# A change to a kernel

A Trainium2 kernel in raw Bass. Each change is traced through the code before it is run; then its result is given, and at the end why.

## The inputs

From the reference program:

~~~python
D_MODEL = 1024
BATCH = 1
SEQ = 256
DEPTH = 1
GRID_W = 64
CTX_LEN = 256
NORM_EPS = 1e-6
N_MOD = 6
NA_HEADS = 16
NA_HEAD_DIM = 64
NA_WIDTH = NA_HEADS * NA_HEAD_DIM
NA_KH = 8
NA_KW = 16
ROPE_BASE = 10000.0
SSD_WIDTH = 2 * D_MODEL
SSD_HEAD_DIM = 64
SSD_HEADS = SSD_WIDTH // SSD_HEAD_DIM
SSD_GROUPS = 4
SSD_STATE = 128
SSD_CONV = 5
SSD_CHUNK = 128
SSD_XBC = SSD_WIDTH + 2 * SSD_GROUPS * SSD_STATE
N_EXPERTS = 16
EXPERT_FF = 2048
EC_CAPACITY_FACTOR = 2
IN_COLS = 3 * NA_WIDTH + SSD_WIDTH + SSD_XBC + 2 * SSD_HEADS + 2 * D_MODEL
DEPTH_2 = 2
HEAD_DIM = 64
A_HEADS = 4
A_VDIM = 2 * HEAD_DIM
B_HEADS = 8
B_BRANCHES = ((128, 1), (512, 4), (2048, 16))
B_BLOCK = 128
C_HEADS = 16
C_Q_RANK = 384
C_KV_RANK = 256
C_NOPE = 64
C_ROPE = 32
C_VDIM = 64
C_SCALE = (C_NOPE + C_ROPE) ** -0.5
IDX_HEADS = 8
IDX_DIM = 64
IDX_ROPE = 32
TOPK_MAX = 256
Q_BLOCK = 128
D_FF = 4 * D_MODEL
PLE_DIM = 256
ROPE_THETA = 10000.0
EPS = 1e-6
N_EVEN = (DEPTH_2 + 1) // 2
F32 = jnp.float32
def setup_inputs(seed=0):
    out = dict(first_inputs(seed))
    for name, value in second_inputs(seed + 1).items():
        if name != "x":
            out[name + "_2"] = value
    return out
def setup_inputs(seed=0):
    import zlib
    import numpy as np
    out = dict(_drawn_inputs(seed))
    spreads = {}
    factors = {'norm_post_ffn': 3.268,
     'na_rpb': 7.136,
     'ssd_d_skip': 4.442,
     'g_cq_2': 2.743,
     'g_ckv_2': 5.435}
    for name, (base, spread) in spreads.items():
        noise = np.random.default_rng([zlib.crc32(name.encode()), seed]).standard_normal(out[name].shape)
        drawn = base * np.exp(spread * noise) if base else spread * noise
        out[name] = jnp.asarray(drawn.astype(out[name].dtype))
    for name, factor in factors.items():
        out[name] = (out[name] * factor).astype(out[name].dtype)
    return out
~~~

## The kernel

This version passes the check below. Parts that the changes do not touch are left out, as marked.

~~~python
from contextlib import ExitStack
import numpy as np
import concourse.bass as bass
from concourse import mybir
F32 = mybir.dt.float32
F32R = mybir.dt.float32r
ALU = mybir.AluOpType
ACT = mybir.ActivationFunctionType
AX = mybir.AxisListType
P = 128
L = 256
TT = L // P
D = 1024
KT = D // P
EPS = 1e-6
NEG = -1e30
# ... lines 17 to 24 left out
NE, FF, CAP = 16, 2048, 32
# ... lines 26 to 33 left out
ADA_FIRST, ADA_SET = 4, 4
# ... lines 35 to 97 left out
def layouts(v):
# ... lines 99 to 127 left out
    bias = np.where(ok[None], a["na_rpb"][0][:, dr, dc], f(NEG)).astype(f)
# ... lines 129 to 163 left out
def build(nc, d, out):
    es = ExitStack()
    with es:
        def sb(name, shape, dt=F32):
            return es.enter_context(nc.sbuf_tensor(name, shape, dt))
        def sem(name):
            return es.enter_context(nc.semaphore(name))
# ... lines 171 to 189 left out
        router = sb("router", [P, KT, NE])
# ... lines 191 to 197 left out
        small = sb("small", [P, 64])
        epsc = sb("epsc", [P, 1])
        bank = [es.enter_context(nc.psum_tensor(f"bank{i}", [P, 512], F32)) for i in range(8)]
# ... lines 201 to 208 left out
        ident, ones = cm("ident"), cm("ones")
# ... lines 210 to 231 left out
        dve_step, act_step, pool_step = sem("dve_step"), sem("act_step"), sem("pool_step")
        grow_in, grow_loaded = sem("grow_in"), sem("grow_loaded")
# ... lines 234 to 238 left out
        post_squared, post_gained, post_std, x_done, norm_std, norm_done, turn_ready, hn_made = (sem(n) for n in (
# ... lines 240 to 247 left out
            def link(ins):
                counts[id(s)] = counts.get(id(s), 0) + 1
                ins.then_inc(s, 1)
                eng.wait_ge(s, counts[id(s)])
# ... lines 252 to 407 left out
        def feat_groups(pe, name, blocks, rows, t0, t1, first, n_groups, ready=None):
# ... lines 409 to 482 left out
        MERGE, EXPERTS, ATTENTION, MLP, PLE, LATENT = range(6)
        POSTED, NORMED = [0, 1, 2, 3, 5, 6], [0, 1, 2, 4, 5]
        x_halves = [[xres[:, t, 512 * h:512 * h + 512] for h in range(2)] for t in range(TT)]
        hn = work[:, 0:KT * L].rearrange("p (k l) -> p k l", k=KT)
        xnm = work[:, KT * L:KT * L + TT * D].rearrange("p (t n) -> p t n", t=TT)
# ... lines 488 to 490 left out
        def root_of_rows(act, halves, junk, c, done, squared=None, first=0):
            link = stepper(act, act_step)
            for h, (ready, n, src) in enumerate(halves):
# ... lines 494 to 500 left out
                if h == 0:
                    link(act.activation(small[:, c + 2:c + 3], small[:, c:c + 1], ACT.Identity, bias=epsc[:, :], scale=1.0 / D))
            act.activation(small[:, c + 3:c + 4], small[:, c + 1:c + 2], ACT.Sqrt, bias=small[:, c + 2:c + 3], scale=1.0 / D).then_inc(done, 1)
        def norm_act(act, end, t):
            root_of_rows(act, [(x_done, 4 * end + 2 * t + h + 1, x_halves[t][h]) for h in range(2)],
                         [xnm[:, t, 512 * h:512 * h + 512] for h in range(2)], 48 + 8 * t, norm_std)
        def norm_dve(dve, end, t):
# ... lines 508 to 510 left out
            dve.wait_ge(norm_std, 2 * NORMED.index(end) + t + 1)
            link(dve.reciprocal(small[:, c:c + 1], small[:, c - 1:c]))
            for h in range(2):
                dve.tensor_scalar(xnm[:, t, 512 * h:512 * h + 512], x_halves[t][h], small[:, c:c + 1], None, ALU.mult).then_inc(norm_done, 1)
# ... lines 515 to 523 left out
                    wait_turned(pe, end, 3 + k // 4)
            return ready
        def wait_turned(pe, end, n):
# ... lines 527 to 533 stand in the diff
                    pe.wait_ge(x_done, 4 * end + 2 * t + j + 1)
                    src = xres[:, t, :]
                for k in range(4):
                    last = pe.transpose(turn_bank(end, t, j)[:, k * P:(k + 1) * P], src[:, (4 * j + k) * P:(4 * j + k + 1) * P], ident)
                last.then_inc(turn_ready, 1)
        def turned_tile(dve, end, t, mul=None, parts=False, lower=None):
            link = stepper(dve, dve_step)
            lower = hn_lo if lower is None else lower
            for j in range(2):
                dve.wait_ge(turn_ready, 4 * end + 2 * t + j + 1)
                dst = hn[:, 4 * j:4 * j + 4, t * P:(t + 1) * P]
                src = turn_bank(end, t, j)[:, :].rearrange("p (k q) -> p k q", k=4)
                if mul is None and parts:
                    hi, lo = (x[:, 4 * j:4 * j + 4, t * P:(t + 1) * P] for x in (hn_hi, gate_lo))
                    link(dve.tensor_copy(hi, src))
                    dve.tensor_tensor(lo, src, hi, ALU.subtract).then_inc(hn_made, 1)
# ... lines 550 to 581 left out
        def gained(dve, end, tmp, t, h):
            dve.wait_ge(post_squared, 4 * POSTED.index(end) + 2 * t + h + 1)
            dve.tensor_tensor(tmp[:, 2 * t + h, :], bank[4 + 2 * t + h][:, :], grow[:, 512 * h:512 * h + 512], ALU.mult).then_inc(post_gained, 1)
        def residual(dve, end, tmp, t):
            link = stepper(dve, dve_step)
            c = 36 + 8 * t
            dve.wait_ge(post_std, 2 * POSTED.index(end) + t + 1)
            link(dve.reciprocal(small[:, c:c + 1], small[:, c - 1:c]))
            dve.wait_ge(post_gained, 4 * POSTED.index(end) + 2 * t + 2)
            for h in range(2):
                x = x_halves[t][h]
                dve.scalar_tensor_tensor(x, tmp[:, 2 * t + h, :], small[:, c:c + 1], x, ALU.mult, ALU.add).then_inc(x_done, 1)
        def close_dve(dve, end, tmp, mul=None, parts=False, together=False, before_last=None):
# ... lines 595 to 629 left out
        whole_made, upper_made = sem("whole_made"), sem("upper_made")
        x_taken, ctx_taken, x_made, ctx_made = sem("x_taken"), sem("ctx_taken"), sem("x_made"), sem("ctx_made")
        mul1_ready, first_halves = sem("mul1_ready"), sem("first_halves")
        def first_root(act, i):
            act.wait_ge(sq_done, 2 * i + 2)
            act.activation(small[:, 8 + 2 * i:10 + 2 * i], small[:, 2 * i:2 * i + 2], ACT.Sqrt, bias=epsc[:, :], scale=1.0 / D).then_inc(std_done, 1)
        def first_norm(dve, i, src, xn):
# ... lines 637 to 639 left out
            for t in range(TT):
                dve.tensor_scalar(xn[:, t, :], src[:, t, :], small[:, 16 + 2 * i + t:17 + 2 * i + t], None, ALU.mult).then_inc(xn_done, 1)
# ... lines 642 to 647 left out
        def upper_rows(act, i, k):
            act.activation(hT_hi[:, k, i * L:(i + 1) * L], (xT, cT)[i][:, k, :], ACT.Identity,
                           bias=(mod, modc)[i][:, k:k + 1], scale=mul1[:, i, k:k + 1]).then_inc(upper_made, 1)
        def whole_rows(dve, i, k):
            dve.tensor_scalar((x_whole, c_whole)[i][:, k, :], (xT, cT)[i][:, k, :], mul1[:, i, k:k + 1],
                              (mod, modc)[i][:, k:k + 1], ALU.mult, ALU.add).then_inc(whole_made, 1)
        def lower_rows(eng, i, k, made):
            eng.wait_ge(whole_made, KT * i + k + 1)
            eng.wait_ge(upper_made, KT * i + k + 1)
            eng.tensor_tensor(hT_lo[:, k, i * L:(i + 1) * L], (x_whole, c_whole)[i][:, k, :], hT_hi[:, k, i * L:(i + 1) * L],
                              ALU.subtract).then_inc(made, 1)
# ... lines 659 to 698 left out
        def ada_set(pe, i, b, row=0):
            wait_chunk(pe, f"ada{i}")
            w = slot(f"ada{i}")
            left = 2 * (ADA_SET - 1 - row)
# ... lines 703 to 782 left out
        router_sum = small[:, 0:NE]
# ... lines 784 to 787 left out
        def grow_pe(pe, i, gdiag):
            pe.wait_ge(gdiag_ready, 2 * i + 2)
            for h in range(2):
                pe.matmul(bank[4 + h][:, :], ones, gdiag[:, 4 * h:4 * h + 4, :], start=True, stop=True).then_inc(grow_ready, 1)
# ... lines 792 to 893 left out
        def att_dve(dve, A, after, lam_of=None, between={}):
            link = stepper(dve, dve_step)
            n = A.units * A.parts
            def bias(i):
# ... lines 898 to 958 left out
        def head_values(A, v, PT, heads, causal, first, store, banks=(4, 5)):
# ... lines 960 to 1017 left out
        def first_queries(pe):
            x = [t[:, :, 0:L] for t in hT]
            def add(w, b, k, i, first=False, last=False):
                return pe.matmul(bank[b][:, 0:L], w[:, k, b % 2 * P:b % 2 * P + P], x[i][:, k, :], start=first, stop=last,
                                 skip_group_check=True)
# ... lines 1023 to 1293 left out
        sp = work[:, dt_at:dt_at + 6 * 256].rearrange("p (i t h) -> p i t h", i=6, t=4)
# ... lines 1295 to 1301 left out
        (dt_rest, dt_table, dt_ready, acs_at_ready, acs_done, dt_made, at_done, ctxw_done,
         sums_out) = (sem(n) for n in (
            "dt_rest", "dt_table", "dt_ready", "acs_at_ready", "acs_done", "dt_made", "at_done",
            "ctxw_done", "sums_out"))
        (pad_zero, conv_done, conv_silu, xt_ready, xt_done, xw_done, h0_ready, h0_done, yoff_ready, yoff_done, cb_ready,
         cb_done, seg_lowered, seg_exp, seg_done, y_ready, y_gated, y_sq, y_tot, y_std, y_norm) = (sem(n) for n in (
# ... lines 1308 to 1310 left out
        abc_in = [sem(f"abc_in{i}") for i in range(2)]
# ... lines 1312 to 1326 left out
        gdiag4 = r4.take(KT, P)
        merged = sem("merged")
        o_gates_y_rounded, o_y_made = sem("o_gates_y_rounded"), sem("o_y_made")
        oT_hi, oT_lo = parts_in_work("oT_hi", [P, KT, L], r4.at), parts_in_work("oT_lo", [P, KT, L], AFTER_H)
        r4.take(KT * L)
# ... lines 1332 to 1338 stand in the diff
            name, i, t1 = ((f"xs{g}", b, 2 * L), (f"b{g}", 0, 2 * L), (f"c{g}", 0, L))[max(0, b - GB + 1)]
            feat_groups(pe, name, i, hT, 0, t1, GROUP[f"xs{g}"] + b, 1)
        dtT = kT_halves[0].rearrange("p b l -> p (b l)")[0:2 * SSD_HEADS, 0:2 * L]
# ... lines 1342 to 1347 left out
        def dt_rows_act(act):
            act.wait_ge(dt_made, 1)
            act.copy(dtT, bank[5][0:2 * SSD_HEADS, 0:2 * L]).then_inc(dt_table, 1)
        def dt_rows_turn(pe):
            pe.wait_ge(dt_table, 1)
            for i in range(4):
                last = pe.transpose(bank[5][:, 64 * i:64 * i + 64], dtT[:, i * P:(i + 1) * P], ident[0:2 * SSD_HEADS, 0:2 * SSD_HEADS])
            last.then_inc(gemm_ready, 1)
        def dt_sums(pe):
            pe.wait_ge(dt_ready, 1)
            F, B = slice(0, 32), slice(32, 64)
            def total(col, terms):
                for i, (m, tile, cols) in enumerate(terms):
                    r = pe.matmul(bank[4][:, col:col + 32], m, av[:, tile, cols], start=i == 0, stop=i == len(terms) - 1)
# ... lines 1362 to 1364 left out
            total(32, [(ge, 0, B), (ones, 1, B)])
# ... lines 1366 to 1370 left out
            total(224, [(lt, 3, B), (ones, 2, B)]).then_inc(acs_at_ready, 1)
# ... lines 1372 to 1376 left out
        def dt_exp_act(act):
            act.activation(nega, heads[:, 0:64], ACT.Exp).then_inc(dt_table, 1)
            act.wait_ge(dt_rest, 1)
            act.activation(sp[:, 2], sp[:, 1], ACT.Exp).then_inc(dt_table, 1)
        def dt_log_act(act):
            act.wait_ge(dt_rest, 2)
            act.activation(sp[:, 4], sp[:, 3], ACT.Ln).then_inc(dt_table, 1)
        def sums_act(act):
# ... lines 1385 to 1387 left out
            act.activation(eacs, b[:, 0:128].rearrange("p (t h) -> p t h", t=TT), ACT.Exp).then_inc(ctxw_done, 1)
            act.activation(wctx, b[:, 128:256].rearrange("p (t h) -> p t h", t=TT), ACT.Exp).then_inc(ctxw_done, 1)
        dt_x, dt_na, dt_e, dt_u, dt_ln, dt_t = (sp[:, i] for i in range(6))
        def dt_exponents_dve(dve):
# ... lines 1392 to 1394 left out
            dve.tensor_tensor(dt_x, ps, heads[:, 64:128].unsqueeze(1).broadcast_to([P, 4, 64]), ALU.add).then_inc(gemm_freed, 1)
            dve.wait_ge(gemm_freed, n + 1)
            dve.scalar_tensor_tensor(dt_na, dt_x, -1.0, dt_x, ALU.mult, ALU.min).then_inc(dt_rest, 1)
        def dt_quotients_dve(dve):
            link = stepper(dve, dve_step)
            dve.wait_ge(dt_table, 3)
            dve.tensor_scalar(dt_u, dt_e, 1.0, None, ALU.add).then_inc(dt_rest, 1)
# ... lines 1402 to 1429 left out
        def ssd_pool(pool):
# ... lines 1431 to 1434 left out
            for name in units:
                if SPLIT[SPLIT.index(name) - 1].startswith("z"):
                    pool.wait_ge(lo_made, SPLIT.index(name))
# ... lines 1438 to 1444 left out
        def pair_product(pe, g, blk):
# ... lines 1446 to 1450 left out
            for t in range(TT):
                pe.matmul(o[:, t * P:(t + 1) * P], yoff[:, t, blk * P:(blk + 1) * P], ident, start=t == 0, stop=False,
                          skip_group_check=True)
# ... lines 1454 to 1705 left out
        def ssd_dve(dve):
# ... lines 1707 to 1728 left out
            def split_z(g, u):
                dve.wait_ge(lo_made, SPLIT.index(f"z{g}_{u}"))
# ... lines 1731 to 1835 left out
            normalise(g)
            dve.wait_ge(o_gates_y_rounded, 1)
            dve.tensor_tensor(oT_lo[:, :, :], oT, oT_hi[:, :, :], ALU.subtract).then_inc(o_y_made, 1)
# ... lines 1839 to 1856 stand in the diff
            feat_groups(pe, "na", 0, (oT_hi, oT_lo), 0, L, GROUP["na"], 8)
            grow_pe(pe, 0, gdiag4)
# ... lines 1859 to 1874 left out
            pe.wait_ge(grow_in, 2)
            rows_product3(pe, "out", (uT_hi, uT_lo), lambda pe: turn_tile(pe, MERGE, 0), merged)
            logits(pe, 0)
        MERGE_UNITS = [n for n in SPLIT if n.startswith(("na_", "ssd_", "out"))][3:]
        def merge_act(act):
# ... lines 1880 to 1882 left out
            for i in range(2):
                h = slice(8 * i, 8 * i + 8)
                act.wait_ge(y_norm, 8 * i + 8)
                act.copy(yT_hi[:, h, :], yT[:, h, :]).then_inc(o_gates_y_rounded, 1)
            act.activation(gT[:, 8:16, :], gT[:, 8:16, :], ACT.Sigmoid).then_inc(o_gates_y_rounded, 1)
            for name in MERGE_UNITS:
# ... lines 1889 to 1903 stand in the diff
            def split_next():
                split_lower(dve, next(merge_splits))
            for i in range(2):
                h = slice(8 * i, 8 * i + 8)
                dve.wait_ge(o_gates_y_rounded, i + 3)
                dve.tensor_tensor(yT_lo[:, h, :], yT[:, h, :], yT_hi[:, h, :], ALU.subtract).then_inc(o_y_made, 1)
# ... lines 1910 to 1918 left out
            for i in range(8):
# ... lines 1920 to 1923 left out
                link(dve.tensor_tensor(uT[:, i, :], uT[:, i, :], ut[:, i % 2, :], ALU.add))
                link(dve.tensor_copy(uT_hi[:, i, :], uT[:, i, :]))
                dve.tensor_tensor(uT_lo[:, i, :], uT[:, i, :], uT_hi[:, i, :], ALU.subtract).then_inc(merged, 1)
# ... lines 1927 to 1933 left out
            for h in range(2):
                gained(dve, MERGE, tmp4, 0, h)
            residual(dve, MERGE, tmp4, 0)
            norm_dve(dve, MERGE, 0)
# ... lines 1938 to 1943 stand in the diff
        pick5 = parts_in_work("pick5", [P, TT, NE, CAP], 0)
        r5 = Region(SPARE_AT[0])
# ... lines 1946 to 1953 left out
        pg = r5.take(2, 2, L)
        assert r5.at >= GDIAG_AT + KT * P
        aff = r5.take(TT, NE)
        affT = r5.take(L)
        left = r5.take(L)
        top = r5.take(4, 8)
        place = r5.take(3, L)
        code = r5.take(TT, NE)
        xn_hi, xn_lo = parts_in_work("xn_hi", [P, TT, D], r5.at), parts_in_work("xn_lo", [P, TT, D], KT * L)
# ... lines 1963 to 1966 left out
        (logits_ready, aff_max, aff_exp, aff_done, aff_code_turned, place_pick_ready, gather_ready, gather_read,
         pgt_ready, pgt_done, pgate_done, pg_zeroed, xn_rounded, xn_split) = (sem(n) for n in (
             "logits_ready", "aff_max", "aff_exp", "aff_done", "aff_code_turned", "place_pick_ready",
             "gather_ready", "gather_read", "pgt_ready", "pgt_done", "pgate_done", "pg_zeroed", "xn_rounded", "xn_split"))
        (expert_used, gate_ready, up_ready, down_ready, xg_staged, pg_staged, gate_acted, hid_done, hid_turned, hid_copied,
         yo_done, scattered) = (sem(n) for n in (
             "expert_used", "gate_ready", "up_ready", "down_ready", "xg_staged", "pg_staged", "gate_acted", "hid_done",
# ... lines 1974 to 2013 stand in the diff
            for k in range(first, last):
                n, b = KT * half + k, bank[2 + k % 2][:, 0:HALF * CAP]
                if n >= 2:
# ... lines 2017 to 2024 stand in the diff
        def gathered(dve, half):
            for k in range(KT):
                dve.wait_ge(gather_ready, KT * half + k + 1)
                dve.tensor_scalar(xgT[:, HALF * (1 - half):HALF * (2 - half), k, :],
                                  bank[2 + k % 2][:, 0:HALF * CAP].rearrange("p (e c) -> p e c", e=HALF),
                                  mul2[:, k:k + 1], mod[:, 24 + k:25 + k], ALU.mult, ALU.add).then_inc(gather_read, 1)
        def turn_gates(pe):
            for g in range(8):
                if g >= 2:
                    pe.wait_ge(pgt_done, g - 1)
                for i in range(4):
                    e, t = 2 * g + i // 2, i % 2
                    pe.wait_ge(pgate_done, 2 * e + t + 1)
                    last = pe.transpose(bank[g % 2][:, i * P:(i + 1) * P], pick_g[:, (2 * e + t) % NE], ident)
                last.then_inc(pgt_ready, 1)
        def route_pool(pool):
            pool.wait_ge(grow_ready, 2)
            grow_pool_in(pool, 1, gdiag4)
            pool.wait_ge(rows_ready, ROWS["out"] + 4)
            pool.memset(pg, 0.0).then_inc(pg_zeroed, 1)
# ... lines 2045 to 2051 stand in the diff
                    pool.wait_ge(pgt_ready, (i - NE) // 4 + 1)
                pool.tensor_tensor(pick_g[:, i % NE], pick5[:, t, e, :].unsqueeze(1).broadcast_to([P, 4, CAP]),
                                   aff[:, t, e:e + 1].unsqueeze(2).broadcast_to([P, 4, CAP]), ALU.mult).then_inc(pgate_done, 1)
        def route_dve(dve):
# ... lines 2056 to 2080 stand in the diff
            for r in range(CAP // 8):
# ... lines 2082 to 2092 stand in the diff
                    dve.tensor_tensor(pick5[:, t, experts], code[:, t, experts].unsqueeze(2).broadcast_to([P, HALF, CAP]),
                                      numbers.unsqueeze(1).broadcast_to([P, HALF, CAP]), ALU.is_equal).then_inc(place_pick_ready, 1)
            picks(0)
# ... lines 2096 to 2098 left out
        more = work[:, MORE_AT:MORE_AT + MORE * SLOT].rearrange("p (s n) -> p s n", s=MORE)
        spare = [work[:, at:at + SLOT] for at in SPARE_AT]
        more_full = [sem(f"more_full{i}") for i in range(MORE)]
# ... lines 2102 to 2109 stand in the diff
            return FIRST_PLACE[:k].count(FIRST_PLACE[k]) if first else k // PLACES
        def expert_place(s):
            return (None, s) if s < MORE else ((FE + s - MORE) % SLOTS, None)
        def expert_full(first, k):
            if first and k in SPARE_CHUNKS:
                return spare_full[SPARE_CHUNKS.index(k)]
# ... lines 2116 to 2125 left out
        def expert_memory(first, k):
            if first and k in SPARE_CHUNKS:
                return spare[SPARE_CHUNKS.index(k)]
# ... lines 2129 to 2132 left out
        def expert_pe(pe, e, e2):
# ... lines 2134 to 2137 left out
            for which, ready in ((0, gate_ready), (1, up_ready)):
# ... lines 2139 to 2142 left out
                for c in range(4):
# ... lines 2144 to 2148 left out
                    for k2 in range(2):
                        for n in range(4):
                            last = pe.matmul(bank[which][32 * n:32 * n + 32, :], rows[:, 2 * c + k2, :],
# ... lines 2152 to 2159 stand in the diff
            pe.wait_ge(hid_done, e + 2)
            for b in range(4):
                last = pe.transpose(bank[2][:, b * P:(b + 1) * P], hid[:, e2, b * P:(b + 1) * P], ident)
# ... lines 2163 to 2165 left out
            for n in range(4):
# ... lines 2167 to 2169 left out
                for b in range(4):
                    for half in range(2):
                        q = 2 * half + b % 2
                        last = pe.matmul(bank[3][32 * q:32 * q + 32, :], hidT[:, e2, b * P + 32 * n:b * P + 32 * n + 32],
                                         w[:, b, 512 * half:512 * half + 512], start=n == 0 and b < 2,
                                         stop=n == 3 and b >= 2, tile_position=(0, 32 * q))
                last.then_inc(expert_used if n < 3 else down_ready, 1)
                if first and n == 1:
                    turn_gates(pe)
# ... lines 2179 to 2189 stand in the diff
            with pe.Fori(1, NE // 2) as i:
                for e2 in range(2):
                    expert_pe(pe, 2 * i + e2, e2)
        def expert_act(act, e, e2):
# ... lines 2194 to 2196 left out
            act.copy(hidT[:, e2, :], bank[2][:, :]).then_inc(hid_copied, 1)
# ... lines 2198 to 2200 left out
            act.copy(yo[:, e2, :], bank[3][:, :]).then_inc(yo_done, 1)
# ... lines 2202 to 2211 left out
        def expert_dve(dve, e, e2, at):
            dve.wait_ge(scattered, 4 * e + 4)
            dve.tensor_scalar(xg[:, e2], xgT[:, bass.ds(e + at, 1)].rearrange("p e k c -> p (e k) c"), 1.0, None, ALU.mult).then_inc(xg_staged, 1)
            for half in range(2):
                p0 = 64 * half
                dve.tensor_scalar(pg[p0:p0 + 64, e2, half, :], PgT[p0:p0 + 64, bass.ds(e, 1), :].rearrange("p e l -> p (e l)"),
# ... lines 2218 to 2221 left out
        def experts_dve(dve):
            dve.sem_inc(hid_done, 1)
            dve.sem_inc(scattered, 8)
# ... lines 2225 to 2235 left out
        def expert_dve_first(dve, e):
            dve.wait_ge(scattered, 4 * e + 4)
# ... lines 2238 to 2240 left out
            else:
                dve.tensor_scalar(xg[:, e], xgT[:, HALF + e], 1.0, None, ALU.mult).then_inc(xg_staged, 1)
            dve.wait_ge(gate_acted, e + 2)
# ... lines 2244 to 2249 stand in the diff
        tab_in, pT_in = sem("tab_in"), sem("pT_in")
        hid_crossed, hid_squared, hid_rounded, hid_made = sem("hid_crossed"), sem("hid_squared"), sem("hid_rounded"), sem("hid_made")
        HID = AFTER_N + KT * L
# ... lines 2253 to 2259 left out
        tmpm = xnm.rearrange("p t (h n) -> p (t h) n", h=2)
# ... lines 2261 to 2283 left out
        def take_ple(act, l, i):
            t, h = i // 2, i % 2
            act.wait_ge(pp_ready, 4 * l + i + 1)
            act.copy(ppl[:, t, 512 * h:512 * h + 512], ple_bank(i)[:, :]).then_inc(pp_taken, 1)
# ... lines 2288 to 2328 left out
        def mlp_act(act, l):
            units = units_of(l)
            split_upper(act, units[SPLIT_EARLY])
            def round_hid(m):
                act.wait_ge(hid_squared, 2 * UPS * l + m + 1)
                act.copy(hid_hi[:, m, :], hid_s[:, m % HID_BUFS, :]).then_inc(hid_rounded, 1)
            for i in range(UPS):
                for m in (2 * i, 2 * i + 1):
# ... lines 2337 to 2340 left out
                    act.copy(hid_s[:, m % HID_BUFS, :], bank[n % 4][:, L:2 * L]).then_inc(hid_crossed, 1)
# ... lines 2342 to 2355 left out
        def mlp_dve(dve, l):
            units = units_of(l)
            dve.wait_ge(lo_made, SPLIT.index(units[SPLIT_EARLY]))
            split_lower(dve, units[SPLIT_EARLY])
            def lower_hid(m):
                dve.wait_ge(hid_rounded, 2 * UPS * l + m + 1)
                dve.tensor_tensor(hid_lo[:, m, :], hid_s[:, m % HID_BUFS, :], hid_hi[:, m, :], ALU.subtract).then_inc(hid_made, 1)
            for i in range(UPS):
                for m in (2 * i, 2 * i + 1):
# ... lines 2365 to 2367 left out
                    dve.tensor_tensor(s, s, bank[n % 4][:, 0:L], ALU.add).then_inc(gemm_freed, 1)
# ... lines 2369 to 2503 left out
        def ab_proj_dve(dve):
# ... lines 2505 to 2520 left out
            for i in range(2):
                dve.tensor_tensor_reduce(out=oA[:, i, 0:HD], in0=hv[:, 2 * i, :], in1=hv[:, 2 * i + 1, :], scale=1.0, scalar=0.0,
                                         op0=ALU.mult, op1=ALU.add, accum_out=lam[:, i:i + 1]).then_inc(lam_sub_sum, 1)
# ... lines 2524 to 2566 left out
        def ab_att_act(act):
# ... lines 2568 to 2572 left out
            act.activation(sub[:, 1, :], sub[:, 0, :], ACT.Sqrt, bias=epsc[:, :], scale=1.0 / P).then_inc(lam_sub_root, 1)
# ... lines 2574 to 2576 left out
        def ab_att_dve(dve):
# ... lines 2578 to 2585 left out
            dve.tensor_reduce(sub[:, 0, :], oA2, AX.X, ALU.add).then_inc(lam_sub_sum, 1)
# ... lines 2587 to 2623 left out
        q_rotated, sel_done = sem("q_rotated"), sem("sel_done")
        (c_std, c_norm, c_rot, ct_ready, ct_out, ix_ready, ix_relu, ix_added) = (sem(n) for n in (
             "c_std", "c_norm", "c_rot", "ct_ready", "ct_out", "ix_ready", "ix_relu", "ix_added"))
        AC = Attention(2 * C_HEADS, 1, lambda u: causal_w(unit(u)[1]), lambda u: bsel[:, unit(u)[1], 0:causal_w(unit(u)[1])], C_SCALE, lambda i: s_c[:, i % SOFT, :], pr_c,
                       lambda u: PT_c[:, head_of(u) % 3, 0:unit(u)[1] + 1, unit(u)[1] * P:unit(u)[1] * P + P], (3, 6), (1, 2, 7, 0))
        AC.together = 1
        AC.values_first = counted["values"]
# ... lines 2631 to 2637 stand in the diff
        def turned_latent_input(dve, t):
            turned_tile(dve, PLE, t, pc("mix_pre2", 8, 8), True, cin_lo)
        def c_pe(pe):
# ... lines 2641 to 2730 left out
        def c_act(act):
# ... lines 2732 to 2739 left out
            def round_latent(i):
                act.wait_ge(ct_ready, i + 1)
                gain = pc("cq", i) if i < 3 else pc("ckv", i - 3)
                act.activation(latT_hi[:, i, :], latent_bank(i)[:, 0:L], ACT.Copy, scale=gain).then_inc(lat_rounded, 1)
            for i, (c, t) in enumerate(((1, 0), (0, 0), (0, 1), (1, 1))):
# ... lines 2745 to 2747 left out
                act.copy(cct[:, t, 512 * c:512 * c + w], bank[n % 4][:, 0:w]).then_inc(gemm_freed, 1)
# ... lines 2749 to 2801 left out
        def c_dve(dve):
            link = stepper(dve, dve_step)
            def turned_block(i):
                b = latent_bank(i)
                dve.wait_ge(ct_ready, i + 1)
                if i < 5:
                    gain = pc("cq", i) if i < 3 else pc("ckv", i - 3)
                    dve.wait_ge(lat_rounded, ROUNDED_ROWS + i + 1)
# ... lines 2810 to 2862 left out
            for qt in range(TT):
                w = causal_w(qt)
                a, m = acc[:, qt, 0:w], mask_of(0, qt)
                for h in range(IDX_HEADS):
                    n = IDX_HEADS * qt + h
                    dve.wait_ge(ix_relu, n + 1)
                    dve.scalar_tensor_tensor(a, relu[:, n % 2, 0:w], wi[:, qt, h:h + 1], m if h == 0 else a, ALU.mult, ALU.add).then_inc(ix_added, 1)
# ... lines 2870 to 2879 left out
            dve.wait_ge(lo_made, SPLIT.index("uq_3"))
# ... lines 2881 to 2885 left out
        out_in = sem("out_in")
        block = es.enter_context(nc.Block())
        @block.sync
        def _(sp):
            sp.dma_start(cc, d["cc"]).then_inc(first_in, 16)
            sp.dma_start(ident, d["cst"][:, 0:P]).then_inc(first_in, 16)
            def load(c):
                src, kt, n, _ = chunks[c]
                if c >= SLOTS and chunks[c - SLOTS] is not None:
                    sp.wait_ge(*chunks[c - SLOTS][3])
                sp.dma_start(ring[:, c % SLOTS, 0:kt * n], src).then_inc(slot_full[c % SLOTS], 16)
            for c in range(FE):
                load(c)
                if c == ADA_FIRST - 1:
                    sp.dma_start(pcol[:, :], d["pcol"]).then_inc(pcol_in, 16)
                elif c == CHUNK["q0_0"]:
                    sp.dma_start(ctx, d["ctx"].rearrange("(t p) n -> p t n", p=P)).then_inc(ctx_in, 16)
                    sp.dma_start(cst[:, P:NCST], d["cst"][:, P:NCST]).then_inc(tables_in, 16)
                elif c == CHUNK["q0_1"]:
                    sp.dma_start(tab_na, d["tab"][:, 0:4, :]).then_inc(tables_in, 16)
                    sp.dma_start(heads[:, :], d["heads"].partition_broadcast(P).rearrange("q o n -> q (o n)")).then_inc(tables_in, 16)
                    sp.dma_start(tokt[:, :, :, :], d["tokt"]).then_inc(tables_in, 16)
                    sp.dma_start(router[:, :, :], d["w_router"].rearrange("(t p) n -> p t n", p=P)).then_inc(tables_in, 16)
# ... lines 2909 to 2912 left out
            def expert_left(k, e):
                which, c = k // 4, k % 4
                if c == 3:
                    return (gate_ready, up_ready, down_ready)[which], e + 1
                return expert_used, e * 9 + (3 * which + c + 1)
            def load_first_expert():
                sources = list(expert_sources(0))
                def bring(k):
                    sp.dma_start(expert_memory(True, k), sources[k]).then_inc(expert_full(True, k)[0], 16)
                sp.wait_ge(gemm_ready, GROUP["ssd"] + 8)
# ... lines 2923 to 2937 stand in the diff
                    if k >= PLACES:
                        sp.wait_ge(*expert_left(k - PLACES, e))
                    else:
                        sp.wait_ge(*expert_left(12 - PLACES + k, e - 1))
                    sp.dma_start(expert_memory(False, k), src).then_inc(expert_full(False, k)[0], 16)
            load_first_expert()
            with sp.Fori(1, NE) as e:
                load_expert(e)
            after = FE + EXPERT_KEPT * NE
            for c in range(after, len(chunks)):
                if c < after + SLOTS:
                    sp.wait_ge(*expert_left(12 - SLOTS + c - after, NE - 1))
                load(c)
            for t, h, done in ((0, slice(0, D), 2), (1, slice(0, 512), 3), (1, slice(512, D), 4)):
                sp.wait_ge(x_done, 4 * 7 + done)
                sp.dma_start(out[0, t * P:(t + 1) * P, h], xres[:, t, h]).then_inc(out_in, 16)
            sp.wait_ge(out_in, 48)
# ... lines 2955 to 3065 left out
~~~

## The check

Each version is built for the chip and then run in the instruction-level simulator with its race detector on. The run must end, and the outputs must be finite and agree with the reference within bounds. A version can fail by a data race, a semaphore race, a deadlock, NaN or inf, wrong values, a read of memory that it has not written, or a refusal by the build. The simulator fills memory that was never written with NaN and refuses most reads of bytes that still belong to an earlier tile.

## Change 1, to the kernel above

~~~diff
--- before.py
+++ after.py
@@ -527,7 +527,7 @@
             pe.wait_ge(hn_made, 4 * (end - 1) + n)
         def turn_tile(pe, end, t):
             for j in range(2):
-                if end in NORMED:
+                if end in NORMED and (end, t) != (MERGE, 1):
                     pe.wait_ge(norm_done, 4 * NORMED.index(end) + 2 * t + j + 1)
                     src = xnm[:, t, :]
                 else:
@@ -1332,7 +1332,7 @@
         uT_hi, uT_lo = oT_hi, parts_in_work("uT_lo", [P, KT, L], UT_AT)
         yT_hi, yT_lo = parts_in_work("yT_hi", [P, 16, L], r4.at), parts_in_work("yT_lo", [P, 16, L], AFTER_O)
         r4.take(16 * L)
-        row_turned, row_turned_act = sem("row_turned"), sem("row_turned_act")
+        row_turned, shift_ready = sem("row_turned"), sem("shift_ready")
         def conv_of(b):
             return conv[:, b] if b < 5 else convC.unsqueeze(1)
         def x_block(pe, g, b):
@@ -1839,18 +1839,19 @@
             dve.wait_ge(lo_made, SPLIT.index("na_0"))
             for u in range(3):
                 split_lower(dve, f"na_{u}")
-        def logits_start(pe, t):
-            pe.matmul(bank[t][:, 0:NE], ones, router_sum, start=True, stop=False)
+        def logits_start(pe):
+            pe.matmul(bank[0][:, 0:NE], ones, router_sum, start=True, stop=False)
+        def logits_shift(pe):
+            pe.matmul(bank[1][:, NE:2 * NE], ones, router_sum, start=True, stop=True).then_inc(shift_ready, 1)
         def logits(pe, t):
             for k in range(KT):
                 if t == 0 and k == 0:
                     pe.wait_ge(row_turned, 2)
-                    logits_start(pe, t)
-                elif k == 0:
-                    pe.wait_ge(row_turned, 3)
-                elif t == 1 and k == 4:
-                    pe.wait_ge(row_turned_act, 1)
-                last = pe.matmul(bank[t][:, 0:NE], hn[:, k, t * P:(t + 1) * P], router[:, k, :], start=False, stop=k == KT - 1)
+                    logits_start(pe)
+                elif t == 1 and k % 4 == 0:
+                    pe.wait_ge(row_turned, 3 + k // 4)
+                last = pe.matmul(bank[t][:, 0:NE], hn[:, k, t * P:(t + 1) * P], router[:, k, :],
+                                 start=t == 1 and k == 0, stop=k == KT - 1)
             last.then_inc(logits_ready, 1)
         def merge_pe(pe):
             pe.wait_ge(o_y_made, 1)
@@ -1889,15 +1890,12 @@
                 split_upper(act, name)
             for t in range(TT):
                 post_act(act, MERGE, rows_ready, [ROWS["out"] + j + 1 for j in range(4)], tmp4, t)
-                if t == 1:
+                norm_act(act, MERGE, t)
+                if t == 0:
                     round_rows(act, 0)
-                norm_act(act, MERGE, t)
         def turned_row(dve, t, j):
             dve.wait_ge(turn_ready, 4 * MERGE + 2 * t + j + 1)
             dve.tensor_copy(hn[:, 4 * j:4 * j + 4, t * P:(t + 1) * P], bank[2 * t + j][:, :].rearrange("p (k q) -> p k q", k=4)).then_inc(row_turned, 1)
-        def turned_row_act(act, t, j):
-            act.wait_ge(turn_ready, 4 * MERGE + 2 * t + j + 1)
-            act.copy(hn[:, 4 * j:4 * j + 4, t * P:(t + 1) * P], bank[2 * t + j][:, :].rearrange("p (k q) -> p k q", k=4)).then_inc(row_turned_act, 1)
         def merge_dve(dve):
             link = stepper(dve, dve_step)
             merge_splits = iter(MERGE_UNITS)
@@ -1938,6 +1936,7 @@
             gained(dve, MERGE, tmp4, 1, 0)
             for j in range(2):
                 turned_row(dve, 0, j)
+            route_lower(dve, 0)
             gained(dve, MERGE, tmp4, 1, 1)
             residual(dve, MERGE, tmp4, 1)
         MORE_AT = AFTER_N
@@ -1974,40 +1973,49 @@
              "hid_turned", "hid_copied", "yo_done", "scattered"))
         def route_exp(act, t):
             act.wait_ge(aff_max, t + 1)
-            act.activation(aff[:, t, :], bank[t][:, 0:NE], ACT.Exp, bias=small[:, 26 + t:27 + t],
+            act.activation(aff[:, t, :], (bank[0][:, 0:NE], aff[:, 1, :])[t], ACT.Exp, bias=small[:, 26 + t:27 + t],
                            accum_out=small[:, 28 + t:29 + t]).then_inc(aff_exp, 1)
         def round_rows(act, t):
             act.wait_ge(norm_done, 4 * NORMED.index(MERGE) + 2 * t + 2)
             act.copy(xn_hi[:, t, :], xnm[:, t, :]).then_inc(xn_rounded, 1)
+        def round_row(act, h):
+            cols = slice(512 * h, 512 * h + 512)
+            act.wait_ge(norm_done, 4 * NORMED.index(MERGE) + 2 + h + 1)
+            act.copy(xn_hi[:, 1, cols], xnm[:, 1, cols]).then_inc(xn_rounded, 1)
+        def route_lower(dve, t):
+            dve.wait_ge(xn_rounded, t + 1)
+            dve.wait_ge(turn_ready, 4 * MERGE + 2 * t + 2)
+            dve.tensor_tensor(xn_lo[:, t, :], xnm[:, t, :], xn_hi[:, t, :], ALU.subtract).then_inc(xn_split, 1)
+        def route_lower_half(dve, h):
+            cols = slice(512 * h, 512 * h + 512)
+            dve.wait_ge(xn_rounded, 2 + h)
+            dve.tensor_tensor(xn_lo[:, 1, cols], xnm[:, 1, cols], xn_hi[:, 1, cols], ALU.subtract).then_inc(xn_split, 1)
         def route_act(act):
             route_exp(act, 0)
-            turned_row_act(act, 1, 1)
-            round_rows(act, 1)
+            round_row(act, 0)
             route_exp(act, 1)
+            round_row(act, 1)
             grow_out(act.copy, act, 1)
         def turned_gates_act(act):
             for g in range(8):
                 act.wait_ge(pgt_ready, g + 1)
                 act.copy(PgT.rearrange("p e l -> p (e l)")[:, 512 * g:512 * g + 512], bank[g % 2][:, :]).then_inc(pgt_done, 1)
         def route_pe(pe):
-            grow_pe(pe, 1, gdiag4)
-            logits_start(pe, 1)
+            logits_shift(pe)
             turn_tile(pe, MERGE, 1)
             logits(pe, 1)
             pe.wait_ge(aff_done, 2)
             for t in range(TT):
                 last = pe.transpose(bank[2][0:NE, t * P:(t + 1) * P], aff[:, t, :], ident)
             last.then_inc(aff_code_turned, 1)
-            pe.wait_ge(pg_zeroed, 1)
-            for j in (2, 3, 0, 1):
-                if j == 0:
-                    pe.wait_ge(grow_in, 4)
-                pe.matmul(bank[4 + j][:, :], pg[:, 0, 0, 0:P], pg[:, 0].rearrange("p h l -> p (h l)"), start=True, stop=False, skip_group_check=True)
-            pe.wait_ge(place_pick_ready, 1)
-            for t in range(TT):
-                last = pe.transpose(bank[3][:, NE * t:NE * t + NE], place[0:NE, 2, t * P:(t + 1) * P], ident[0:NE, 0:NE])
-            last.then_inc(aff_code_turned, 1)
-            gather(pe, 0, 0, 4)
+            grow_pe(pe, 1, gdiag4)
+            for i in range(2):
+                pe.wait_ge(place_pick_ready, i + 1)
+                for t in range(TT):
+                    c = NE * t
+                    last = pe.transpose(bank[(1, 3)[i]][:, c:c + NE], place[0:NE, 2 * i, t * P:(t + 1) * P], ident[0:NE, 0:NE])
+                last.then_inc(aff_code_turned, 1)
+            gather(pe, 0, 0, 2)
         HALF = NE // 2
         def gather(pe, half, first, last):
             experts = slice(HALF * half, HALF * half + HALF)
@@ -2017,8 +2025,8 @@
                     pe.wait_ge(gather_read, n - 1)
                 for t in range(TT):
                     if k == 0:
-                        pe.wait_ge(place_pick_ready, 2 * half + t + 2)
-                        pe.wait_ge(xn_split, t + 1)
+                        pe.wait_ge(place_pick_ready, 2 * half + t + 3)
+                        pe.wait_ge(xn_split, 2 * t + 1)
                     pe.matmul(b, xn_hi[:, t, k * P:(k + 1) * P], pick5[:, t, experts], start=t == 0, stop=False)
                     done = pe.matmul(b, xn_lo[:, t, k * P:(k + 1) * P], pick5[:, t, experts], start=False, stop=t == TT - 1)
                 done.then_inc(gather_ready, 1)
@@ -2045,7 +2053,7 @@
             for i in range(2 * NE):
                 e, t = i // 2, i % 2
                 if i % NE == 0:
-                    pool.wait_ge(place_pick_ready, 3 + 2 * (i // NE))
+                    pool.wait_ge(place_pick_ready, 4 + 2 * (i // NE))
                 if i == 0:
                     pool.wait_ge(expert_used, SPARE_CHUNKS[0] + 1)
                 if i >= NE:
@@ -2056,25 +2064,25 @@
             link = stepper(dve, dve_step)
             def largest(t):
                 dve.wait_ge(logits_ready, t + 1)
-                link(dve.tensor_reduce(small[:, 24 + t:25 + t], bank[t][:, 0:NE], AX.X, ALU.max))
+                if t == 1:
+                    link(dve.scalar_tensor_tensor(aff[:, 1, :], bank[1][:, 0:NE], small[:, 60:61], router_sum, ALU.mult, ALU.add))
+                link(dve.tensor_reduce(small[:, 24 + t:25 + t], (bank[0][:, 0:NE], aff[:, 1, :])[t], AX.X, ALU.max))
                 dve.tensor_scalar(small[:, 26 + t:27 + t], small[:, 24 + t:25 + t], -1.0, None, ALU.mult).then_inc(aff_max, 1)
             def shares(t):
                 dve.wait_ge(aff_exp, t + 1)
                 link(dve.reciprocal(small[:, 30 + t:31 + t], small[:, 28 + t:29 + t]))
                 dve.tensor_scalar(aff[:, t, :], aff[:, t, :], small[:, 30 + t:31 + t], None, ALU.mult).then_inc(aff_done, 1)
-            def lower_rows(t):
-                dve.wait_ge(xn_rounded, t + 1)
-                dve.wait_ge(turn_ready, 4 * MERGE + 2 * t + 2)
-                dve.tensor_tensor(xn_lo[:, t, :], xnm[:, t, :], xn_hi[:, t, :], ALU.subtract).then_inc(xn_split, 1)
+            for j in range(2):
+                turned_row(dve, 1, j)
             largest(0)
-            lower_rows(0)
+            dve.wait_ge(shift_ready, 1)
+            link(dve.tensor_copy(router_sum, bank[1][:, NE:2 * NE]))
             norm_dve(dve, MERGE, 1)
-            turned_row(dve, 1, 0)
+            link(dve.memset(place[0:NE, 1, :], 1.0))
+            largest(1)
             shares(0)
-            link(dve.memset(place[0:NE, 1, :], 1.0))
-            lower_rows(1)
-            largest(1)
             shares(1)
+            route_lower_half(dve, 0)
             dve.wait_ge(aff_code_turned, 1)
             link(dve.tensor_copy(affT[0:NE, :], bank[2][0:NE, 0:L]))
             src = affT
@@ -2082,11 +2090,15 @@
                 link(dve.max(top[0:NE, r, :], src[0:NE, :]))
                 link(dve.match_replace(left[0:NE, :], top[0:NE, r, :], src[0:NE, :], -1.0))
                 src = left
-            link(dve.tensor_scalar(place[0:NE, 0, :], left[0:NE, :], -1.0, None, ALU.is_equal))
-            link(dve.tensor_tensor_scan(place[0:NE, 2, :], place[0:NE, 1, :], place[0:NE, 0, :], 0.0, ALU.mult, ALU.add))
-            dve.tensor_tensor(place[0:NE, 2, :], place[0:NE, 2, :], place[0:NE, 0, :], ALU.mult).then_inc(place_pick_ready, 1)
+            dve.tensor_scalar(place[0:NE, 0, :], left[0:NE, :], -1.0, None, ALU.is_equal).then_inc(place_pick_ready, 1)
+            dve.wait_ge(place_pick_ready, 1)
+            dve.tensor_tensor_scan(place[0:NE, 2, :], place[0:NE, 1, :], place[0:NE, 0, :], 0.0, ALU.mult, ALU.add).then_inc(place_pick_ready, 1)
+            route_lower_half(dve, 1)
+            chosen, placed = (bank[i][:, 0:TT * NE].rearrange("p (t e) -> p t e", t=TT) for i in (1, 3))
             dve.wait_ge(aff_code_turned, 2)
-            link(dve.tensor_copy(code, bank[3][:, 0:2 * NE].rearrange("p (t e) -> p t e", t=TT)))
+            link(dve.tensor_copy(code, chosen))
+            dve.wait_ge(aff_code_turned, 3)
+            link(dve.tensor_tensor(code, code, placed, ALU.mult))
             def picks(half):
                 experts = slice(HALF * half, HALF * half + HALF)
                 for t in range(TT):
@@ -2102,8 +2114,8 @@
         spare_full = [(pcol_in, 32), (ctx_in, 32)]
         PLACES = SLOTS + MORE
         assert 12 % PLACES == 0 and EXPERT_KEPT == 12 // PLACES * SLOTS
-        SPARE_CHUNKS = 1, 5
-        FIRST_PLACE = [2, None, 3, 4, 5, None, 0, 1, 2, 3, 4, 5]
+        SPARE_CHUNKS = 2, 5
+        FIRST_PLACE = [2, 3, None, 4, 5, None, 0, 1, 2, 3, 4, 5]
         def place_of(first, k):
             return FIRST_PLACE[k] if first else k % PLACES
         def round_of(first, k):
@@ -2152,8 +2164,8 @@
                                              w[:, k2, 512 * n:512 * n + 512], start=c == 0 and k2 == 0,
                                              stop=c == 3 and k2 == 1, tile_position=(0, 32 * n))
                     last.then_inc(expert_used if c < 3 else ready, 1)
-                    if first and k < 2:
-                        gather(pe, 0, 4 + 2 * k, 6 + 2 * k)
+                    if first and k < 3:
+                        gather(pe, 0, 2 + 2 * k, 4 + 2 * k)
                     if first and k == 7:
                         gather(pe, 1, 0, KT)
                         pe.wait_ge(gather_read, 2 * KT)
@@ -2179,11 +2191,13 @@
             pe.wait_ge(yo_done, e + 2)
             if first:
                 pe.wait_ge(pgt_done, 8)
+                pe.wait_ge(grow_in, 4)
+                pe.wait_ge(pg_zeroed, 1)
             pe.wait_ge(pg_staged, 2 * e + 2)
             for t in range(TT):
                 for half in range(2):
                     pe.matmul(bank[4 + 2 * t + half][:, :], pg[:, e2, half, t * P:(t + 1) * P], yo[:, e2, :],
-                              start=False, stop=False, skip_group_check=True).then_inc(scattered, 1)
+                              start=first, stop=False, skip_group_check=True).then_inc(scattered, 1)
         def experts_pe(pe):
             for e in range(2):
                 expert_pe(pe, e, e)
@@ -2244,6 +2258,7 @@
             dve.wait_ge(up_ready, e + 1)
             dve.tensor_tensor(hid[:, e, :], bank[1][:, :], sg[:, e, :], ALU.mult).then_inc(hid_done, 1)
             dve.wait_ge(pgt_done, 1)
+            dve.wait_ge(pg_zeroed, 1)
             for half in range(2):
                 p0 = 64 * half
                 dve.tensor_scalar(pg[p0:p0 + 64, e, half, :], PgT[p0:p0 + 64, e, :], 1.0, None, ALU.mult).then_inc(pg_staged, 1)
@@ -2631,7 +2646,7 @@
         AC.hooks = head_values(AC, v_c, PT_c, C_HEADS, True, counted["values"], lambda blk: oTc[:, blk, :])
         N_TURNED = 7
         C_LOWERED = "qi_1", "uk", "uv", "uq_0", "uq_1", "uq_2"
-        lat_rounded, ROUNDED_ROWS = xn_rounded, TT
+        lat_rounded, ROUNDED_ROWS = xn_rounded, TT + 1
         latT = latT_hi, latT_lo
         def latent_bank(i):
             return bank[(6, 7, 4, 5, 6, 7, 6)[i]]
@@ -2923,15 +2938,15 @@
                 bring(6)
                 bring(7)
                 sp.wait_ge(gemm_freed, GROUP["ssd"] + 8)
-                bring(1)
-                for k in (0, 2, 3, 4):
+                bring(2)
+                for k in (0, 1, 3, 4):
                     sp.wait_ge(*chunks[FE - SLOTS + FIRST_PLACE[k] - MORE][3])
                     bring(k)
                 sp.wait_ge(x_done, 4 * MERGE + 4)
                 sp.wait_ge(grow_ready, 4)
                 bring(5)
                 for k in range(8, 12):
-                    sp.wait_ge(*expert_left((0, 2, 3, 4)[k - 8], 0))
+                    sp.wait_ge(*expert_left((0, 1, 3, 4)[k - 8], 0))
                     bring(k)
             def load_expert(e):
                 for k, src in enumerate(expert_sources(e)):
~~~

### Trace

1. The hunks in order.
- `turn_tile`: for `(MERGE, 1)` it transposes raw `xres` after `x_done`.
- `row_turned_act` is replaced by `shift_ready`.
- `logits_start` writes `bank[0]` only; new `logits_shift` writes `bank[1][:, 16:32]`; `logits(1)` starts its own group and waits for `row_turned` 3, 4.
- `merge_act`: `round_rows(0)` follows `norm_act(0)`.
- `merge_dve`: `route_lower(0)` added.
- `route_exp(1)` reads `aff[:, 1]`; `round_row` and `route_lower_half` work in halves; `route_pe` moves `grow_pe(1)`, drops the zeroing matmuls with the waits `pg_zeroed`, `grow_in>=4`, and does two transpose rounds into banks 1 and 3.
- `gather`, `route_pool`: new counts.
- `route_dve`: reordered; tile 1 scaled by `small[:, 60]`; `code = chosen*placed`.
- `SPARE_CHUNKS`, `FIRST_PLACE`, gather schedule, SP load order.
- Scatter: `start=first`, two waits added; DVE waits for `pg_zeroed`.
- `ROUNDED_ROWS` becomes 3.

2. Counts. `row_turned`: 2 from tile 0, then 3 and 4 from `turned_row(dve, 1, j)`; PE waits `3 + k // 4`. `xn_rounded`: 1, 2, 3, and `ROUNDED_ROWS = TT + 1` = 3. `xn_split`: 1 (tile 0), 2, 3; `gather` waits `2*t+1` = 1, 3. `place_pick_ready`: 1 (is_equal), 2 (scan), 3 to 6 (picks); `gather` waits 3, 4, 5, 6 and pool waits 4, 6. `aff_code_turned`: 1, 2, 3, with DVE waits 1, 2, 3. Each semaphore has one incrementing engine, and all counts agree.

3. A cycle of waits? ACT: post(0), norm_act(0), `round_rows(0)` waits `norm_done>=2`, which `norm_dve(MERGE, 0)` gives before anything from ACT's post(1). DVE `route_lower(0)` needs `xn_rounded>=1`, met there. In routing, PE `turn_tile(1)` needs `x_done` 3, 4 from `residual(1)`; DVE `turned_row(1, j)` follows; `largest(0)`, then `shift_ready` (PE's first route instruction); `norm_dve(1)` needs `norm_std>=2` from merge ACT. ACT order exp(0), round_row(0), exp(1), round_row(1), `grow_out`. `grow_pe(1)` now follows `aff_done>=2`, which needs `aff_exp>=2`, given before `grow_out`. SP's `bring(5)` needs `grow_ready>=4`, reached before the experts. No cycle appears.

4. `logits_shift` writes bank 1, which tile 0's second transpose filled. Is DVE done reading it? PE waited `row_turned>=2` in `logits(0)`, earlier on its queue. Closed by that wait.

5. `logits(1)` at k=0 has `start=True` in bank 1 while DVE later does `tensor_copy(router_sum, bank[1][:, NE:2 * NE])`. The Trainium skill, page "PSUM — Partial Sum Buffer", states that a first matmul clears bits and leaves data, so columns 16:32 keep the shift. Can the two engines meet on bank 1? PE begins `logits(1)` after `row_turned>=3`, posted by `turned_row(1, 0)`. DVE then runs `turned_row(1, 1)`, `largest(0)`, and the copy out of bank 1. PE's matmuls k=0..3 may be running at `turned_row(1, 1)`, and k=4..7 start only once `row_turned>=4` arrives. DVE's copy comes after one linked reduce and one `tensor_scalar`; its only wait is `shift_ready>=1`, which is met long before. `logits_ready>=2` is awaited only later, in `largest(1)`. Nothing orders the matmuls into `bank[1][:, 0:16]` against the DVE read of `bank[1][:, 16:32]`. The same page states that two engines on one bank and quadrant collide even at disjoint columns. Both accesses span 128 partitions. This is an unordered pair on bank 1; the bytes are disjoint, so it is a bank conflict and not a byte overlap.

6. The copy overwrites `router_sum` = `small[:, 0:16]`. Its readers `logits_start` and `logits_shift` are covered: `shift_ready` is posted by the latter, and the matmuls complete in order. The `link` orders the copy before the later `scalar_tensor_tensor`. Closed.

7. `small[:, 60:61]`: `norm_act` uses `c = 48 + 8 * t` = 56 for t=1, and the root lands in column 59. `norm_dve` writes the reciprocal of column `c-1` into `c`, which fits c = 60; the line that sets `c` is left out. The write is linked and precedes `largest(1)`. Value: raw logits times 1/rms plus shift equals the normed logits, because the scale is per token, which is per partition. One PSUM tensor input only, so the operand is legal.

8. `aff[:, 1]` is now written earlier, by DVE in `largest(1)`, after `logits_ready>=2`; before, ACT wrote it after the same chain. In-place Exp follows `aff_max>=2`. No new exposure.

9. `xn_lo` lies at `KT * L`, the offset of `xnm` in `work`. `xnm` tile 0 is floats 2048..3072, tile 1 is 3072..4096. If the parts are 2 bytes wide, `xn_lo` tile 0 covers 2048..2560 and tile 1 covers 2560..3072, inside `xnm` tile 0. `route_lower(0)` waits `xn_rounded>=1` and `turn_ready>=2`, so both readers of tile 0 are done. `route_lower_half` comes later on DVE, behind many links. If the parts are 4 bytes wide, the write is in place after `xn_rounded>=2+h`. `parts_in_work` is left out; both widths close.

10. `xn_hi[:, 0]` is written by ACT before post(1) instead of after it, that is possibly while PE still runs the `out` product for tile 1 and `tmp4` is live. The wait `norm_done>=2` is unchanged and was passed at a later point before. `post_act` receives all four `rows_ready` values, but which it awaits for t=0, and where `r5.at` lies against `uT_hi`, `uT_lo`, is left out. No verdict from here.

11. Banks 2 and 3: tile 1's transposes now start after `x_done` 3, 4, presumably into banks 2, 3 as `turned_row` reads `bank[2*t+j]`. The `affT` transposes into bank 2 follow `aff_done>=2`. `chosen` into bank 1 follows `place_pick_ready>=1`, after every DVE read of the logits. `gather` k=0 in bank 2 and k=1 in bank 3 follow `place_pick_ready>=3`, posted after the linked `code` product. The first expert's up product in bank 1 follows `gather`, so `chosen` is read. `grow_pe(1)` writes banks 4, 5 after `aff_done`, later than `x_done` 4. All ordered.

12. `code`: mask times running count equals the earlier product. The scan waits `place_pick_ready>=1`, and PE's read of `place[:, 0]` is a read beside a read.

13. Scatter with `start=first`. The definition of `first` in `expert_pe` is left out. Under `if first` stand `turn_gates(pe)` and `gather(pe, 1, 0, KT)`, whose counts (`gather_read`, `2 * KT`; `pgt_done`, 8) allow one execution only, so it holds for expert 0 alone. Each of banks 4 to 7 is written whole by one matmul, so the start replaces the zeroing. `grow_in>=4` guards banks 4, 5.

14. Expert chunks. Places: k=0 to 2, k=1 to 3, k=3 to 4, k=4 to 5, spare for 2 and 5; k=8..11 reuse 2..5 after `expert_left` of 0, 1, 3, 4. `round_of` gives 0 then 1. Pool waits `expert_used>=3`, which is `expert_left(2, 0)`. Gathers run 0:2, 2:4, 4:6, 6:8, complete. Gather k=2 waits `gather_read>=1`. `bring(2)` takes the same spare under the same wait.

15. Weighing. Counts, values and waits close. The one unordered pair shown by printed lines is step 5: DVE reads bank 1 while PE may write the tile 1 logits there, and both the copy and the matmuls k=4..7 come after `turned_row(1, 1)`, so overlap is likely. Whether the detector judges PSUM by bank or by bytes, the Trainium skill does not say; by bytes the version would pass. The forecast is a bank conflict on bank 1, reported as a data race.

Verdict before the run: it fails with a data race (chance of passing: 36 in 100).

### Result

The version failed with a data race.

~~~text
PsumBankConflict: PSUM bank conflict (core 0): DVE READ(bank1) and the earlier PE WRITE(bank1) both use PSUM bank 1, partitions 0-31, and nothing orders them: the earlier instruction is PE instruction #3434 and engine DVE is only synchronized with PE instructions through #3426.
Prior Instruction I-4502 :  PE Matmult out=[dt.float32@bank1_set:[[512, 128], [1, 16]]] in=[dt.float32@router_set+112:[[128, 128], [1, 16]], dt.float32@work_set+1920:[[29120, 128], [1, 128]]] start_tensor_calc=False stop_tensor_calc=True tile_size=(128, 128) tile_position=(0, 0)  update:S[logits_ready]++1
Current Instruction I-12720 : DVE TensorCopy wait:S[shift_ready]>=1 out=[dt.float32@small_set:[[64, 128], [1, 16]]] in=[dt.float32@bank1_set+16:[[512, 128], [1, 16]]]  update:S[dve_step]++1
Prior Instruction Traceback:
  File 
~~~

## Trying a fix

Step 5 found this fault: PE #3434, a write to `bank1` columns 0-15, is unordered with the DVE `TensorCopy` of columns 16-31, since DVE knows PE only through #3426. The linked copy must precede the `row_turned` post that releases `logits(pe, 1)`.

~~~diff
--- before.py
+++ after.py
@@ -2073,9 +2073,9 @@
                 link(dve.reciprocal(small[:, 30 + t:31 + t], small[:, 28 + t:29 + t]))
                 dve.tensor_scalar(aff[:, t, :], aff[:, t, :], small[:, 30 + t:31 + t], None, ALU.mult).then_inc(aff_done, 1)
+            dve.wait_ge(shift_ready, 1)
+            link(dve.tensor_copy(router_sum, bank[1][:, NE:2 * NE]))
             for j in range(2):
                 turned_row(dve, 1, j)
             largest(0)
-            dve.wait_ge(shift_ready, 1)
-            link(dve.tensor_copy(router_sum, bank[1][:, NE:2 * NE]))
             norm_dve(dve, MERGE, 1)
             link(dve.memset(place[0:NE, 1, :], 1.0))
~~~

The copy now completes before `turned_row(dve, 1, 0)` posts `row_turned` 3, for which `logits(pe, 1)` waits. PE issues `logits_shift` before `turn_tile`, so no wait closes a cycle, and no count changes. `router_sum` is rewritten only after both of its matmuls. The remaining risk is a second fault that the first one hid, in left-out memory offsets or in the expert part; it is moderate. Chance of passing: 84 in 100.

The patched version passed the check.

The run confirms that the linked copy, placed ahead of the `row_turned` post that releases `logits(pe, 1)`, closes the conflict and that no second fault shows in the simulator; the patched version was not run on a chip. The patch cures the fault and keeps the whole change. The "must" in the try is too strong: by the printed waits the linked copy could also stand in `largest(1)`, after its `logits_ready` wait and before the `scalar_tensor_tensor`. That form was not run.

## Why change 1 failed

The rule comes from the Trainium skill, page "PSUM — Partial Sum Buffer": two engines on one bank and quadrant collide even at different addresses. Before the change there was no shift copy, and DVE read the tile 1 logits in bank 1 only after `logits_ready>=2`. By that page a chip would be harmed when the two accesses overlap: status 1004 and mostly wrong data for the reader.

The trace in hindsight. The forecast was right, and step 5 decided it. The run settles the doubt of step 15: between two engines the detector judges PSUM by bank and partitions, and disjoint columns do not help. The patched version moves only the shift's copy and its wait, and it passed, which settles step 10's open question on `xn_hi` for the simulator. Steps 7, 9, 10, 11 and 13 rested on left-out lines (`c` in `norm_dve`, `parts_in_work`, `post_act`, `turn_bank`, `first`). The trace named no second fault.

To carry over. When a change parks a small result in spare columns of a PSUM bank, list every access to that bank and quadrant by another engine, matmul writes as well as VectorE or ScalarE reads and writes, and check that the waits order the read of the result against each of them. Disjoint columns of one bank give no protection.
